# A change to a kernel

A Trainium2 kernel in raw Bass. Each change is traced through the code before it is run; then its result is given, and at the end why.

## The inputs

From the reference program:

~~~python
D_MODEL = 1024
BATCH = 1
SEQ = 128
DEPTH = 2
DEC_BATCH = 1
DEC_SEQ = 1024
PAST_LEN = 128
GRID_W = 64
EPS = 1e-6
CHUNK = 64
Q_BLOCK = 128
MLA_HEADS = 4
Q_LORA = 256
KV_LORA = 128
NOPE_DIM = 64
ROPE_DIM = 32
MLA_V_DIM = 64
ROPE_BASE = 10000.0
MLA_SCALE = (NOPE_DIM + ROPE_DIM) ** -0.5
GLA_HEADS = 4
GLA_DK = 64
GLA_DV = 64
GLA_GATE_RANK = 16
GLA_TAU = 16.0
GDN_HEADS = 8
GDN_DK = 64
GDN_DV = 64
CONV_W = 3
N_EXPERTS = 16
EXPERT_FF = 1024
EC_CAPACITY = 2
MLA_W = MLA_HEADS * MLA_V_DIM
GLA_QK = GLA_HEADS * GLA_DK
GLA_W = GLA_HEADS * GLA_DV
GDN_QK = GDN_HEADS * GDN_DK
GDN_W = GDN_HEADS * GDN_DV
MIX_W = MLA_W + GLA_W + GDN_W
IN_SIZES = (Q_LORA, KV_LORA, ROPE_DIM,
            GLA_QK, GLA_QK, GLA_W, 2 * GLA_GATE_RANK, GLA_W,
            GDN_QK, GDN_QK, GDN_W, GDN_W, 2 * GDN_HEADS, 2 * GDN_HEADS)
IN_DIM = sum(IN_SIZES)
kernel_name = 'hybrid_mla_gla_gdn_ec_flow_step'
~~~

The reference program's inputs, by name, type and shape:

~~~text
x_prompt: float32 [1, 128, 1024]
x_sample: float32 [1, 1024, 1024]
cache_ckv: float32 [1, 2, 128, 128]
cache_krope: float32 [1, 2, 128, 32]
state_gla: float32 [1, 2, 2, 4, 64, 64]
state_gdn: float32 [1, 2, 2, 8, 64, 64]
c: float32 [1, 1024]
c_ctx: float32 [1024]
w_in: float32 [2, 1024, 3552]
mla_q_norm: float32 [2, 256]
mla_wq_b: float32 [2, 256, 384]
mla_kv_norm: float32 [2, 128]
mla_wkv_b: float32 [2, 128, 512]
gla_wg: float32 [2, 2, 16, 256]
gla_bg: float32 [2, 2, 256]
gla_out_norm: float32 [2, 64]
gdn_conv: float32 [2, 3, 1536]
gdn_a_log: float32 [2, 2, 8]
gdn_dt_bias: float32 [2, 2, 8]
gdn_out_norm: float32 [2, 64]
w_out: float32 [2, 1024, 1024]
w_mod: float32 [2, 1024, 6144]
b_mod: float32 [2, 6144]
sandwich_norms: float32 [2, 4, 1024]
w_router: float32 [2, 1024, 16]
w_e1: float32 [2, 16, 1024, 1024]
w_e3: float32 [2, 16, 1024, 1024]
w_e2: float32 [2, 16, 1024, 1024]
~~~

## The kernel

This version passes the check below. Parts that the changes do not touch are left out, as marked.

~~~python
from contextlib import ExitStack, contextmanager
import numpy as np
import concourse.bass as bass
from concourse import mybir
F32 = mybir.dt.float32
I32 = mybir.dt.int32
U32 = mybir.dt.uint32
ALU = mybir.AluOpType
ACT = mybir.ActivationFunctionType
AX = mybir.AxisListType
P = 128
D = 1024
KD = D // P
DEPTH = 2
SEQ = 128
DEC = 1024
PAST = 128
ROWS = SEQ + DEC
TILES = ROWS // P
# ... lines 20 to 30 left out
GQ = H_GLA * GK
# ... lines 32 to 36 left out
E_N = 16
FF = 1024
KF = FF // P
CAP_S = 2 * DEC // E_N
CAP_P = 2 * SEQ // E_N
CAP = CAP_S + CAP_P
# ... lines 43 to 55 left out
class Stage:
# ... lines 57 to 59 left out
    def sb(self, name, shape, dt=F32):
        return self.ctx.enter_context(self.nc.sbuf_tensor(f"{self.name}_{name}_{self.layer}", shape, dt))
    def ps(self, name, shape, dt=F32):
        return self.ctx.enter_context(self.nc.psum_tensor(f"{self.name}_{name}_{self.layer}", shape, dt))
    def sem(self, name):
        s = self.ctx.enter_context(self.nc.semaphore(f"{self.name}_{name}_{self.layer}"))
        self.sems.append(s)
        if not name.endswith("_steps"):
            self.shared(len(self.sems)).sem_inc(s, 1)
        return s
# ... lines 70 to 77 left out
        st = Stage(nc, name, ctx, layer)
# ... lines 79 to 109 left out
WIDE = 4 * 512
# ... lines 111 to 121 left out
def front(nc, T, B, l):
# ... lines 123 to 145 left out
    with stage(nc, "front", l) as st:
# ... lines 147 to 166 left out
        acc, macc = st.ps("acc", [P, 2, 512]), st.ps("macc", [P, 512])
        tr = st.ps("tr", [P, 5, 512])
# ... lines 169 to 172 left out
        gate = flat(keysT)[:, 3 * D:5 * D].rearrange("p (c d) -> p c d", c=2)
        ygain = flat(out)[:, 0:D]
        taps = xflat.rearrange("p (s j t c) -> p s j t c", s=2, j=3, t=3)
        xhat = flat(keysT)[:, 0:3 * D].rearrange("p (s d) -> p s d", s=3)
        sq = flat(values)[:, 0:2 * D].rearrange("p (s d) -> p s d", s=2)
        ksq = flat(out)[:, D:D + 4 * KVL].rearrange("p (t c) -> p t c", t=4)
        turned = tr[:, 0:4, :].rearrange("p (s b) (k c) -> p s (b k) c", s=2, c=P)
# ... lines 180 to 189 left out
        w_in, w_used = ([st.sem(f"{x}{s}") for s in range(2)] for x in ("w_in", "w_used"))
# ... lines 191 to 199 left out
        mixed, conv_done, sq_done, hss_done, hrs_done, y_done = (st.sem(x) for x in (
# ... lines 201 to 208 left out
        with st.block() as block:
            @block.sync
            def _(sp):
# ... lines 212 to 228 left out
                def store_mod(n):
                    sp.wait_ge(row_done, 4 * (n - own_rows) + 5)
                    for q in range(4):
                        c = n * WIDE + q * 512
                        dst = T["mod"][:, c:c + 512] if n < 3 else T["mod_next"][:, q * 512:(q + 1) * 512]
# ... lines 234 to 241 left out
                def load_wide(i):
# ... lines 243 to 245 left out
                    if n < 3:
                        src = wmod[:, k, n * WIDE:(n + 1) * WIDE]
                    else:
                        src = T["w_mod"][l + 1].rearrange("(k p) n -> p k n", p=P)[:, k, 0:WIDE]
# ... lines 250 to 274 left out
                def store_conv(i):
# ... lines 276 to 280 left out
                    dst = T["qkv"][3 * g * P:(3 * g + 3) * P, p * 512:(p + 1) * 512].rearrange("(t p) c -> p t c", p=P)
# ... lines 282 to 813 left out
CH = 64
GROUPS = 5
KEYS_W = 10 * P
def scan(nc, T, B, l):
    H, G, PR = H_GDN, H_GLA, H_GDN // 2
    chunks = [2, 4, 4, 4, 4]
    first = [0, 2, 6, 10, 14]
# ... lines 821 to 838 left out
    with stage(nc, "scan", l) as st:
# ... lines 840 to 853 left out
        RD = st.sb("RD", [P, 2, 4, 2, PR])
# ... lines 855 to 888 left out
        ident, cumB, strB, m64, dsel = B.ident, B.masks[:, 2, :], B.masks[:, 3, :], B.half_mask, B.dsel
# ... lines 890 to 906 left out
        half = lambda i: slice(i * CH, (i + 1) * CH)
        quad = lambda i: slice(i * 32, (i + 1) * 32)
        before, after = [quad(0), quad(3)], [quad(1), quad(2)]
# ... lines 910 to 913 left out
        with st.block() as block:
            @block.sync
            def _(sp):
                def rows(name, d, at, n, c0, c1):
# ... lines 918 to 920 left out
                    src = T[name][r:r + n, c0:c1].rearrange("(m t) c -> t m c", t=CH)
                    return src[:, ::-1, :] if d else src
                def load_gates(g):
# ... lines 924 to 926 left out
                    for d in range(2):
                        dst = lambda x: x[half(d), g % 2, 0:chunks[g] * H].rearrange("p (m h) -> p m h", h=H)
# ... lines 929 to 937 left out
                def load_v(g):
                    if g > 1:
                        sp.wait_ge(av_p, first[g - 1] + 1)
                    for d in range(2):
                        dst = v[half(d), g % 2, 0:chunks[g]].rearrange("p m h e -> p m (h e)")
# ... lines 943 to 949 left out
                def store_gdn(g, m):
                    c = first[g] + m
                    sp.wait_ge(o_v, c + 2)
                    for d in range(2):
                        dst = rows("scan_b" if d else "scan_f", d, c * CH, CH, GQ, 768)
                        sp.dma_start(dst[:, 0, :], od[half(d), c % 2].rearrange("p h e -> p (h e)")).then_inc(od_out[c % 2], 16)
                def store_gla(h):
                    sp.wait_ge(sg_v, 2 * h + 3)
                    for d in range(2):
                        dst = rows("scan_b" if d else "scan_f", d, h * P, P, 0, GQ)
# ... lines 960 to 1385 left out
            def _(act):
# ... lines 1387 to 1392 left out
                def turned(g, i, which, made, done):
# ... lines 1394 to 1456 left out
                def scores(n):
# ... lines 1458 to 1468 left out
                    if n < UNITS:
                        parts = key_parts(n)
                        for c, (at, size) in enumerate(parts):
                            i = turn["scores", n, c]
                            act.wait_ge(made, i + 2)
                            ins = act.activation(prob[:, n % 2, at:at + size], ring[:, i % 2, 0:size], ACT.Copy)
# ... lines 1475 to 1632 left out
            def _(dve):
                own, step = dsem, Steps()
                def state_gates(g):
                    dve.wait_ge(gate_in[g % 2], 64 * (g // 2) + 65)
                    for d in range(2):
                        src = la[half(d), g % 2, 0:chunks[g] * H].rearrange("p (m r a) -> p a m r", r=PR, a=2)
                        for a in range(2):
                            ins = dve.tensor_copy(RD[half(d), a, 0:chunks[g], d, :], src[:, a])
# ... lines 1641 to 1707 left out
                def gla_state(h, m):
# ... lines 1709 to 1715 left out
                    dve.tensor_tensor(SG[:, n], SG[:, n], pA[:, 0:2, 2 * m * CH:2 * (m + 1) * CH].rearrange("p d (r e) -> p d r e", e=GK), ALU.add).then_inc(own, step())
# ... lines 1717 to 1723 left out
                def first_latents(j):
# ... lines 1725 to 1735 left out
                    cos, sin = (B.rope[:, t, j, :].unsqueeze(1).to_broadcast([P, H_MLA, ROPE // 2]) for j in range(2))
# ... lines 1737 to 1741 left out
                    dve.tensor_tensor(qa[:, s, :, NOPE + 1:QD:2], qtmp[:, 2], qtmp[:, 3], ALU.add).then_inc(own, step())
                    dve.wait_ge(own, step.n)
                    dve.sem_inc(qa_v, 1)
                def attend(i):
# ... lines 1746 to 1749 left out
                    if n < UNITS:
                        w = P if unit(n)[1] == 0 else 9 * P
                        c = slice(n % 2, n % 2 + 1)
                        if n >= 2:
                            dve.wait_ge(exp_a, n)
                        dve.tensor_reduce(top[:, c], prob[:, n % 2, 0:w], AX.X, ALU.max).then_inc(own, step())
                        dve.wait_ge(own, step.n)
                        dve.tensor_scalar(mx[:, c], top[:, c], -MLA_SCALE, None, ALU.mult).then_inc(max_v, 1)
                    if 1 <= n <= UNITS:
                        c = slice((n - 1) % 2, (n - 1) % 2 + 1)
# ... lines 1760 to 1871 left out
def mixer_output(nc, T, B, l):
    W3 = 768
    NH = W3 // GK
    with stage(nc, "mixer", l) as st:
        wout = st.sb("wout", [P, KD, D])
        wr = st.sb("wr", [P, KD, E_N])
        gain = st.sb("gain", [P, 2, GK])
        gate, ygain = st.sb("gate", [P, 2, D]), st.sb("ygain", [P, D])
        o = st.sb("o", [P, 2, D])
# ... lines 1881 to 1883 left out
        oT, xT = st.sb("oT", [P, 2, KD, P]), st.sb("xT", [P, 2, KD, P])
        sq = st.sb("sq", [P, 2, D])
        branch = st.sb("branch", [P, D])
        xhat = st.sb("xhat", [P, 2, D])
        mx, den = st.sb("mx", [P, 2]), st.sb("den", [P, 2])
        ex = st.sb("ex", [P, 2, E_N])
        af = st.sb("af", [P, 2, E_N + 2])
        affT = st.sb("affT", [E_N + 2, ROWS])
        acc, ring = st.ps("acc", [P, 2, D]), st.ps("ring", [P, 2, 4, P])
        lg, at = st.ps("lg", [P, 512]), st.ps("at", [P, 512])
        c_in, w_in, r_in, gate_in = (st.sem(x) for x in ("c_in", "w_in", "r_in", "gate_in"))
# ... lines 1895 to 1904 left out
        with st.block() as block:
            @block.sync
            def _(sp):
                def load(t):
# ... lines 1909 to 1912 left out
                    for dst, src in ((o[:, s, 0:256], T["mla_out"][r:r + P, :]), (o[:, s, 256:], T["scan_f"][r:r + P, :]), (ob[:, s], T["scan_b"][r:r + P, :]),
                                     (z[:, s, 0:GQ], T["proj"][q:q + P, C_GZ:C_DQ]), (z[:, s, GQ:], T["proj"][q:q + P, C_DZ:C_DB])):
                        sp.dma_start(dst, src).then_inc(t_in[s], 16)
                load(0)
                wo = T["w_out"][l].rearrange("(k p) n -> p k n", p=P)
                for k in range(0, KD, 2):
                    sp.dma_start(wout[:, k:k + 2], wo[:, k:k + 2]).then_inc(w_in, 16)
                load(1)
                for c in range(2):
                    sp.dma_start(gate[:, c, :], T["mod"][c, 2 * D:3 * D].partition_broadcast(P)).then_inc(gate_in, 16)
# ... lines 1923 to 1930 left out
                for t in range(0, TILES):
                    if t >= 0:
                        sp.wait_ge(xhat_v, t + 2)
                        sp.dma_start(T["xhat"][t * P:(t + 1) * P, :], xhat[:, t % 2]).then_inc(stored[t % 2], 16)
# ... lines 1935 to 1942 left out
            def _(pool):
                own, step = psem, Steps()
                pool.memset(power[:], -0.5).then_inc(own, step())
                def head_scales(t):
                    if has(t):
                        pool.wait_ge(heads_v, t + 2)
                        r = ss[:, t % 2]
                        pool.tensor_scalar(r, r, GK * EPS, None, ALU.add).then_inc(own, step())
                        pool.wait_ge(own, step.n)
                        pool.tensor_tensor(r, r, power[:], ALU.pow).then_inc(heads_p, 1)
                def row_scale(t, i, done, scaled):
                    if has(t):
                        pool.wait_ge(done, t + 2)
                        r = rs[:, t % 2, i:i + 1]
                        pool.tensor_scalar(r, r, D * EPS, None, ALU.add).then_inc(own, step())
# ... lines 1958 to 1964 left out
            def _(act):
                act.dma_start(gain[:, 0, :], T["gla_out_norm"][l].partition_broadcast(P)).then_inc(c_in, 16)
                act.dma_start(gain[:, 1, :], T["gdn_out_norm"][l].partition_broadcast(P)).then_inc(c_in, 16)
                def branch_square(t):
                    act.wait_ge(y_p, t + 2)
                    act.activation(sq[:, 0], acc[:, t % 2], ACT.Square, accum_out=rs[:, t % 2, 0:1]).then_inc(y_a, 1)
                for t in range(-3, TILES + 2):
# ... lines 1972 to 1979 left out
                    if has(t - 2):
                        act.wait_ge(mx_v, t - 2 + 2)
                        act.activation(ex[:, s], lg[:, 0:E_N], ACT.Exp, bias=mx[:, s:s + 1], accum_out=den[:, s:s + 1]).then_inc(ex_a, 1)
                    if has(t + 3):
                        if t + 3 >= 2:
                            act.wait_ge(y_p, t + 1 + 2)
                        for i in range(2):
                            act.wait_ge(o_p, 2 * (t + 3) + i + 2)
                            act.activation(oT[:, 1 - s, 4 * i:4 * i + 4], ring[:, i], ACT.Copy).then_inc(oT_a, 1)
            @block.tensor
            def _(pe):
                def turn_o(t):
                    pe.wait_ge(o_v, t + 2)
                    for i in range(2):
# ... lines 1994 to 1997 left out
                        for k in range(4):
                            c = (4 * i + k) * P
                            mm = pe.transpose(ring[:, i, k, :], o[:, t % 2, c:c + P], B.ident)
                        mm.then_inc(o_p, 1)
                def turn_x(t):
                    pe.wait_ge(xhat_v, t + 2)
                    for i in range(2):
# ... lines 2005 to 2008 left out
                        for k in range(4):
                            c = (4 * i + k) * P
                            mm = pe.transpose(ring[:, i, k, :], xhat[:, t % 2, c:c + P], B.ident)
                        mm.then_inc(x_p, 1)
                def project(t):
                    pe.wait_ge(oT_a, 2 * t + 3)
                    if t == 0:
                        pe.wait_ge(w_in, 65)
                    if t >= 2:
                        pe.wait_ge(acc_v, t)
                    for n in range(2):
                        for k in range(KD):
                            mm = pe.matmul(acc[:, t % 2, n * 512:(n + 1) * 512], oT[:, t % 2, k, :], wout[:, k, n * 512:(n + 1) * 512], start=k == 0, stop=k == KD - 1)
                    mm.then_inc(y_p, 1)
                def route(t):
# ... lines 2024 to 2027 left out
                    for k in range(KD):
                        mm = pe.matmul(lg[:, 0:E_N], xT[:, t % 2, k, :], wr[:, k, :], start=k == 0, stop=k == KD - 1)
                    mm.then_inc(lg_p, 1)
                def turn_affinity(t):
                    pe.wait_ge(af_v, t + 2)
                    pe.wait_ge(at_v, t + 1)
                    pe.transpose(at[0:E_N + 2, 0:P], af[:, t % 2], B.ident).then_inc(at_p, 1)
# ... lines 2035 to 2048 left out
            def _(dve):
                own, step = dsem, Steps()
                dve.memset(af[:], 0.0).then_inc(own, step())
                def head_sums(t):
# ... lines 2053 to 2055 left out
                    dve.tensor_tensor(m, m, ob[:, s], ALU.add).then_inc(own, step())
# ... lines 2057 to 2059 left out
                    dve.tensor_reduce(ss[:, s], ob[:, s].rearrange("p (h e) -> p h e", e=GK), AX.X, ALU.add).then_inc(heads_v, 1)
                    dve.tensor_tensor(m, m, z[:, s], ALU.mult).then_inc(own, step())
                def head_norms(t):
# ... lines 2063 to 2065 left out
                    dve.tensor_tensor(mh[:, 0:H_GLA], mh[:, 0:H_GLA], gain[:, 0:1, :].to_broadcast([P, H_GLA, GK]), ALU.mult).then_inc(own, step())
                    dve.tensor_tensor(mh[:, H_GLA:], mh[:, H_GLA:], gain[:, 1:2, :].to_broadcast([P, H_GDN, GK]), ALU.mult).then_inc(own, step())
                    dve.wait_ge(own, step.n)
                    dve.wait_ge(heads_p, t + 2)
                    dve.tensor_tensor(mh, mh, ss[:, s].unsqueeze(2).to_broadcast([P, NH, GK]), ALU.mult).then_inc(o_v, 1)
                def modulate(t):
# ... lines 2072 to 2074 left out
                    for i in range(2):
                        dve.wait_ge(x_p, 2 * t + i + 2)
                        for k in range(4 * i, 4 * i + 4):
                            ins = dve.tensor_scalar(xT[:, t % 2, k, :], ring[:, i, k % 4, :], B.scale[:, c, 1, k:k + 1], B.shift[:, c, 1, k:k + 1], ALU.mult, ALU.add)
                        ins.then_inc(xT_v, 1)
                def residual(t):
                    s = t % 2
                    if t == 0:
                        dve.wait_ge(gate_in, 49)
                        for c in range(2):
                            dve.scalar_tensor_tensor(gate[:, c, :], gate[:, c, :], float(D) ** 0.5, ygain[:], ALU.mult, ALU.mult).then_inc(own, step())
# ... lines 2086 to 2091 left out
                    dve.scalar_tensor_tensor(branch[:], acc[:, s], rs[:, s, 0:1], gate[:, 1 if t else 0, :], ALU.mult, ALU.mult).then_inc(acc_v, 1)
                    dve.wait_ge(acc_v, t + 2)
                    dve.tensor_tensor(B.x[:, t, :], B.x[:, t, :], branch[:], ALU.add).then_inc(x_v, 1)
                def normalise(t):
# ... lines 2096 to 2100 left out
                    dve.tensor_scalar(xhat[:, s], B.x[:, t, :], rs[:, s, 1:2], float(D) ** 0.5, ALU.mult, ALU.mult).then_inc(xhat_v, 1)
                def largest(t):
                    s = t % 2
                    dve.wait_ge(lg_p, t + 2)
                    dve.tensor_reduce(mx[:, s:s + 1], lg[:, 0:E_N], AX.X, ALU.max).then_inc(own, step())
                    dve.wait_ge(own, step.n)
                    dve.tensor_scalar(mx[:, s:s + 1], mx[:, s:s + 1], -1.0, None, ALU.mult).then_inc(mx_v, 1)
                def affinity(t):
# ... lines 2109 to 2114 left out
                    dve.tensor_scalar(af[:, s, 0:E_N], ex[:, s], den[:, s:s + 1], None, ALU.mult).then_inc(af_v, 1)
                    dve.wait_ge(af_v, t + 2)
                    dve.tensor_copy(B.aff[:, t, :], af[:, s]).then_inc(own, step())
                for t in range(-3, TILES + 4):
# ... lines 2119 to 2122 left out
                    if t == -3:
                        dve.wait_ge(c_in, 33)
                        dve.tensor_scalar(gain[:], gain[:], float(GK) ** 0.5, None, ALU.mult).then_inc(own, step())
# ... lines 2126 to 2129 left out
                    if has(t + 3):
                        head_norms(t + 3)
                    if has(t - 2):
                        largest(t - 2)
                    if has(t - 2):
                        affinity(t - 2)
                    if has(t - 3):
# ... lines 2137 to 2175 stand in the diff
        with st.block() as block:
            @block.sync
            def _(sp):
# ... lines 2179 to 2192 stand in the diff
                sp.wait_ge(row_in, 16 * (E_N + 2) + 1)
            @block.gpsimd
# ... lines 2195 to 2209 stand in the diff
                gather()
                pool.wait_ge(cleared, 16 * TILES + 1)
                def body(e, s, first):
                    pool.wait_ge(turned, e + 2)
                    pool.wait_ge(idx_done, e + 3)
                    pool.sem_inc(passed, 1)
                    gather()
                    if not first:
                        scatter(e - 1)
                turns(pool, body)
                scatter(E_N - 1)
                pool.wait_ge(gathered, l * ((E_N + 1) * 32) + (E_N + 1) * 32)
            @block.tensor
            def _(pe):
                def turn_x(e):
# ... lines 2225 to 2279 stand in the diff
                            turn_x(e + 1)
# ... lines 2281 to 2291 stand in the diff
                for t in range(TILES):
                    act.dma_start(T["moe"][t * P:(t + 1) * P, :], ye[:]).then_inc(cleared, 16)
                def body(e, s, first):
                    for j in range(KF):
                        act.wait_ge(h_prod, e * KF + j + 2)
# ... lines 2297 to 2303 stand in the diff
                    ins.then_inc(yT_done, 1)
                turns(act, body)
            @block.vector
# ... lines 2307 to 2313 stand in the diff
                    lo, hi = (0, SEQ) if t == 0 else (SEQ, ROWS)
                    a, b = t * P, (t + 1) * P
                    dve.wait_ge(own, step.n)
                    if a > lo:
                        dve.tensor_scalar(junk[:, 0:a - lo], row[:, lo:a], mine, 0.0, ALU.is_ge, ALU.add, accum_out=counts[:, t, 0:1]).then_inc(own, step())
                    dve.tensor_scalar(junk[:, a - lo:hi - lo], row[:, a:hi], mine, 0.0, ALU.is_gt, ALU.add, accum_out=counts[:, t, 1:2]).then_inc(own, step())
                    dve.wait_ge(own, step.n)
                    dve.scalar_tensor_tensor(junk[:, 0:P], row[:, a:b], mine, later[:], ALU.is_equal, ALU.mult, accum_out=counts[:, t, 2:3]).then_inc(own, step())
                def rank_start(e):
                    dve.wait_ge(row_in, 33)
                    dve.tensor_copy(pair[:, :, 1], B.aff[:, :, e]).then_inc(own, step())
                def rank_end():
                    dve.wait_ge(own, step.n)
                    dve.tensor_reduce(rank[:], counts[:], AX.X, ALU.add).then_inc(own, step())
                    dve.wait_ge(own, step.n)
# ... lines 2329 to 2344 stand in the diff
                def modulate(e, s):
# ... lines 2346 to 2367 stand in the diff
                for t in range(4):
                    rank_tile(t)
                modulate(0, 0)
                for t in range(4, TILES):
                    rank_tile(t)
                rank_end()
                dve.wait_ge(cleared, 16 * TILES + 1)
                dve.wait_ge(own, step.n)
                dve.sem_clear(own)
                step.restart()
                def body(e, s, first):
                    for j in range(KF):
                        b = j % 2
                        dve.wait_ge(silu_done, e * KF + j + 2)
# ... lines 2382 to 2415 stand in the diff
    pool_adds = lambda t: sum(u in by_pool for u in range(t + 1))
    with stage(nc, "last", l) as st:
        y = st.sb("y", [P, TILES, D])
        sq = st.sb("sq", [P, 2, D])
        yss, power = st.sb("yss", [P, TILES]), st.sb("power", [P, 1])
        gate, ygain = st.sb("gate", [P, 2, D]), st.sb("ygain", [P, D])
        gate_in, squared, yrs_l, scaled_v, added_l, added_v, stored = (st.sem(x) for x in (
# ... lines 2423 to 2425 left out
        with st.block() as block:
            @block.sync
            def _(sp):
                sp.dma_start(y[:, 0], T["moe"][0:P, :]).then_inc(moe_in[0], 16)
                for c in range(2):
                    sp.dma_start(gate[:, c, :], T["mod"][c, 5 * D:6 * D].partition_broadcast(P)).then_inc(gate_in, 16)
                sp.dma_start(ygain[:], T["sandwich_norms"][l, 3].partition_broadcast(P)).then_inc(gate_in, 16)
                for t in range(1, TILES):
                    sp.dma_start(y[:, t], T["moe"][t * P:(t + 1) * P, :]).then_inc(moe_in[t], 16)
                for t in range(TILES):
# ... lines 2436 to 2439 left out
                    dst = T["y_sample"][0][(t - 1) * P:t * P, :] if t else T["y_prompt"][0]
                    sp.dma_start(dst, B.x[:, t, :]).then_inc(stored, 16)
# ... lines 2442 to 2450 left out
            def _(pool):
                own, step = psem, Steps()
                pool.memset(power[:], -0.5).then_inc(own, step())
                for t in range(TILES + 1):
                    if t < TILES:
                        pool.wait_ge(squared, t + 2)
                        pool.tensor_scalar(yss[:, t:t + 1], yss[:, t:t + 1], D * EPS, None, ALU.add).then_inc(own, step())
                        pool.wait_ge(own, step.n)
                        pool.tensor_tensor(yss[:, t:t + 1], yss[:, t:t + 1], power[:], ALU.pow).then_inc(yrs_l, 1)
                    if t - 1 in by_pool:
                        pool.wait_ge(scaled_v, t - 1 + 2)
                        pool.tensor_tensor(B.x[:, t - 1, :], B.x[:, t - 1, :], y[:, t - 1], ALU.add).then_inc(added_l, 1)
            @block.vector
            def _(dve):
                own, step = dsem, Steps()
                dve.wait_ge(gate_in, 49)
                for t in range(TILES):
                    if t < 2:
                        dve.scalar_tensor_tensor(gate[:, t, :], gate[:, t, :], float(D) ** 0.5, ygain[:], ALU.mult, ALU.mult).then_inc(own, step())
                        dve.wait_ge(own, step.n)
                    dve.wait_ge(yrs_l, t + 2)
                    dve.scalar_tensor_tensor(y[:, t], y[:, t], yss[:, t:t + 1], gate[:, 1 if t else 0, :], ALU.mult, ALU.mult).then_inc(scaled_v, 1)
                    if t not in by_pool:
                        dve.wait_ge(scaled_v, t + 2)
                        dve.tensor_tensor(B.x[:, t, :], B.x[:, t, :], y[:, t], ALU.add).then_inc(added_v, 1)
class Buffers:
    pass
def host_constants():
    j, i = np.arange(P)[:, None], np.arange(P)[None, :]
    up_b = (j >= i).astype(np.float32)
    same = j // CH == i // CH
    masks = np.stack([np.eye(P, dtype=np.float32), up_b, (same & np.where(j < CH, j <= i, j >= i)).astype(np.float32),
                      (same & np.where(j < CH, j > i, j < i)).astype(np.float32)], 1)
    half = ROPE // 2
    freqs = (ROPE_BASE ** (-np.arange(0, half, 2, dtype=np.float32) / half)).astype(np.float32)
    t = np.arange(DEC)
    row, col = (t // GRID_W).astype(np.float32), (t % GRID_W).astype(np.float32)
    ang = np.concatenate([row[:, None] * freqs, col[:, None] * freqs], -1)
# ... lines 2489 to 2499 stand in the diff
        ("new_gdn", (1, DEPTH, 2, H_GDN, GK, GK))]
SCRATCH = [("mod", (2, 6 * D)), ("mod_next", (2, 2 * D)), ("xs", (ROWS, D)), ("proj", (ROWS + 3, IN_DIM)), ("qkv", (ROWS, 3 * DQ)), ("gates", (ROWS, 32)),
           ("gla_la", (ROWS, 2 * GQ)), ("mla_out", (ROWS, 256)), ("keys", (H_MLA, P, 10 * P)), ("vals", (H_MLA, P, 10 * VD)), ("qT", (H_MLA, P, ROWS)), ("scan_f", (ROWS, 768)), ("scan_b", (ROWS, 768)),
           ("xhat", (ROWS, D)), ("affT", (E_N + 2, ROWS)), ("moe", (ROWS, D))]
def build(nc, T, last_stage=99):
    with ExitStack() as ctx:
        B = Buffers()
        sb = lambda n, s: ctx.enter_context(nc.sbuf_tensor(n, s, F32))
        B.gathered = ctx.enter_context(nc.semaphore("gathered"))
        B.scattered = ctx.enter_context(nc.semaphore("scattered"))
        B.x = sb("x_res", [P, TILES, D])
# ... lines 2511 to 2519 stand in the diff
        B.scale = sb("scale", [P, 2, 2, KD])
        B.shift = sb("shift", [P, 2, 2, KD])
        B.qss = sb("qss", [P, TILES])
        B.aff = sb("aff", [P, TILES, E_N + 2])
        ctx.enter_context(nc.allow_non_contiguous_dma(reason="small tables are turned on the way in"))
        load_constants(nc, T, B)
# ... lines 2526 to 2535 left out
def kernel(**inputs):
# ... lines 2537 to 2539 left out
    arrays, T = {}, {}
    for name, a in {**inputs, **host_constants()}.items():
        arrays[f"in_{name}"] = np.ascontiguousarray(a)
        T[name] = nc.dram_tensor(f"in_{name}", arrays[f"in_{name}"].shape, F32, kind="ExternalInput").ap()
    for name, shape in OUTS:
        T[name] = nc.dram_tensor(f"out_{name}", shape, F32, kind="ExternalOutput").ap()
    for name, shape in SCRATCH:
        T[name] = nc.dram_tensor(f"scratch_{name}", shape, F32, kind="Internal").ap()
# ... lines 2548 to 2550 left out
~~~

## The check

Each version is built for the chip and then run in the instruction-level simulator with its race detector on. The run must end, and the outputs must be finite and agree with the reference within bounds. A version can fail by a data race, a semaphore race, a deadlock, NaN or inf, wrong values, a read of memory that it has not written, or a refusal by the build. The simulator fills memory that was never written with NaN and refuses most reads of bytes that still belong to an earlier tile. The race detector takes semaphore waits and drains, with what follows from them, as order. Queue order serves between TensorE's matmuls and transposes, except in the row-tile case below; on another engine it does not order a compute instruction's write after an earlier compute instruction's read, whatever the distance. It also counts as data races, when nothing orders them, two engines on one PSUM bank and 32-partition quadrant, reads included; two matmuls from different row tiles of one tiling mode into one bank and quadrant; and two Pool instructions in which different Q7 cores both read or both write the same 16 partitions, the cores being counted from each operand's start partition. A wait on an engine's compute instruction covers its earlier compute instructions. Most reads of SBUF or PSUM bytes last written under another tensor's name are refused, padding included.

## Change 1, to the kernel above

~~~diff
--- before.py
+++ after.py
@@ -2137,39 +2137,48 @@
                         dve.wait_ge(at_p, t - 3 + 2)
                         dve.tensor_copy(affT[:, (t - 3) * P:(t - 2) * P], at[0:E_N + 2, 0:P]).then_inc(at_v, 1)
 def experts(nc, T, B, l):
-    RING = 4
-    PER = KF // RING
+    RING = 3
+    WIDTH = 2
+    PER = KF // WIDTH
     PER_BANK = 512 // CAP
     with stage(nc, "ffn", l) as st:
-        w1, w3, w2 = (st.sb(x, [P, RING, KD, P]) for x in ("w1", "w3", "w2"))
-        xe, xp = st.sb("xe", [P, D]), st.sb("xp", [CAP_P, D])
+        w1, w3 = (st.sb(x, [P, RING, KD, WIDTH * P]) for x in ("w1", "w3"))
+        w2 = st.sb("w2", [P, RING, WIDTH, D])
+        xe, xp = st.sb("xe", [P, D]), st.sb("xp", [P, P])
         g_idx, s_idx = st.sb("g_idx", [P, 2], I32), st.sb("s_idx", [P, 2], I32)
         xT = st.sb("xT", [P, 2, KD, CAP])
         en = st.sb("en", [P, 2, CAP])
         hT = st.sb("hT", [P, 2, CAP])
         yT = st.sb("yT", [P, KD, CAP])
-        ye, yp = st.sb("ye", [P, D]), st.sb("yp", [CAP_P, D])
+        ye, yp = st.sb("ye", [P, D]), st.sb("yp", [P, P])
         row, row0 = st.sb("row", [P, ROWS]), st.sb("row0", [P, ROWS])
         junk = st.sb("junk", [P, DEC])
         counts = st.sb("counts", [P, TILES, 3])
         rank = st.sb("rank", [P, TILES])
         sel = st.sb("sel", [P, TILES, P])
-        pair = st.sb("pair", [P, TILES, 2])
+        pair = st.sb("pair", [P, TILES, 32])
+        found = st.sb("found", [P, 2 * P])
         later = st.sb("later", [P, P])
-        token, gate = st.sb("token", [P, 2, E_N + 2]), st.sb("gate", [P, 2, E_N + 2])
+        picks = st.sb("picks", [P, E_N + 2, 4])
         acc, hb = st.ps("acc", [P, 3, 512]), st.ps("hb", [P, 2, 512])
         tr, trp = st.ps("tr", [P, D]), st.ps("trp", [P, 512])
-        slot_s, slot_p = trp[:, 0:2], trp[0:CAP_P, 2:4]
+        xpT, ypT = trp[:, 0:P], trp[:, P:2 * P]
+        found_s, found_p = trp[:, 2 * P:3 * P], trp[0:32, 3 * P:4 * P]
+        slot_s, slot_p = trp[:, 2 * P:3 * P], trp[:, 3 * P:3 * P + 32]
         w_in = [st.sem(f"w_in{i}") for i in range(RING)]
         w_used = [st.sem(f"w_used{i}") for i in range(RING)]
         idx_done, turned, xT_done, h_prod, silu_done, h_done, yT_done = (
             st.sem(x) for x in ("idx_done", "turned", "xT_done", "h_prod", "silu_done", "h_done", "yT_done"))
         y_turned, y_done, rows_added, passed = (st.sem(x) for x in ("y_turned", "y_done", "rows_added", "passed"))
-        half_done = st.sem("half_done")
-        row_in, ranked, sel_done, picked = (st.sem(x) for x in ("row_in", "ranked", "sel_done", "picked"))
+        row_in, ranked, sel_done, summed, copied, picked = (st.sem(x) for x in ("row_in", "ranked", "sel_done", "summed", "copied", "picked"))
         zeroed, cleared, dsem = st.sem("zeroed"), st.sem("cleared"), st.sem("dve_steps")
         gathered, scattered = B.gathered, B.scattered
         part = lambda c: acc[:, c // PER_BANK, (c % PER_BANK) * CAP:(c % PER_BANK + 1) * CAP]
+        pieces = lambda name: T[name].rearrange("r (k c) -> (r k) c", c=P)
+        def slot_of(e, j):
+            return (e * PER + j // WIDTH) % RING
+        def fills(e, j):
+            return (e * PER + j // WIDTH) // RING
         def turns(eng, body):
             for e in range(E_N):
                 body(e, e % 2, e == 0)
@@ -2179,14 +2188,14 @@
                 for e, to in enumerate((row0, row)):
                     sp.dma_start(to[:], T["affT"][e:e + 1, :].to_broadcast([P, ROWS])).then_inc(row_in, 16)
                 def body(e, s, first):
-                    for j in range(KF):
-                        r = j % RING
-                        c = slice(j * P, (j + 1) * P)
-                        sp.wait_ge(w_used[r], e * PER + j // RING + 1)
-                        sp.dma_start(w1[:, r], T["w_e1"][l, bass.ds(e, 1), :, c].rearrange("a (k p) n -> p (a k) n", p=P)).then_inc(w_in[r], 16)
-                        sp.dma_start(w3[:, r], T["w_e3"][l, bass.ds(e, 1), :, c].rearrange("a (k p) n -> p (a k) n", p=P)).then_inc(w_in[r], 16)
-                        sp.dma_start(w2[:, r].rearrange("p k n -> p (k n)"), T["w_e2"][l, bass.ds(e, 1), c, :].rearrange("a p n -> p (a n)")).then_inc(w_in[r], 16)
-                        if j == 1:
+                    for j in range(0, KF, WIDTH):
+                        r = slot_of(e, j)
+                        c = slice(j * P, (j + WIDTH) * P)
+                        sp.wait_ge(w_used[r], fills(e, j) + 1)
+                        sp.dma_start(w1[:, r], T["w_e1"][l, e, :, c].rearrange("(k p) n -> p k n", p=P)).then_inc(w_in[r], 16)
+                        sp.dma_start(w3[:, r], T["w_e3"][l, e, :, c].rearrange("(k p) n -> p k n", p=P)).then_inc(w_in[r], 16)
+                        sp.dma_start(w2[:, r], T["w_e2"][l, e, c, :].rearrange("(a p) n -> p a n", p=P)).then_inc(w_in[r], 16)
+                        if j == 0:
                             sp.wait_ge(ranked, e + 3)
                             sp.dma_start(row[:], T["affT"][bass.ds(e + 2, 1), :].to_broadcast([P, ROWS])).then_inc(row_in, 16)
                 turns(sp, body)
@@ -2195,15 +2204,15 @@
             def _(pool):
                 pool.memset(ye[:], 0.0).then_inc(zeroed, 1)
                 def gather():
-                    for dst, n, k in ((xe, P, 0), (xp, CAP_P, 1)):
-                        at = bass.IndirectOffsetOnAxis(ap=g_idx[0:n, k:k + 1].bitcast(U32), axis=0)
-                        pool.indirect_dma_start(dst[:], None, T["xhat"], at).then_inc(gathered, 16)
+                    for dst, src, k in ((xe, T["xhat"], 0), (xp, pieces("xhat"), 1)):
+                        at = bass.IndirectOffsetOnAxis(ap=g_idx[:, k:k + 1].bitcast(U32), axis=0)
+                        pool.indirect_dma_start(dst[:], None, src, at).then_inc(gathered, 16)
                 def scatter(e):
                     pool.wait_ge(y_done, e + 2)
                     pool.sem_inc(passed, 1)
-                    for src, n, k in ((ye, P, 0), (yp, CAP_P, 1)):
-                        at = bass.IndirectOffsetOnAxis(ap=s_idx[0:n, k:k + 1].bitcast(U32), axis=0)
-                        pool.indirect_dma_start(T["moe"], at, src[:], None, compute_op=ALU.add).then_inc(scattered, 16)
+                    for src, dst, k in ((ye, T["moe"], 0), (yp, pieces("moe"), 1)):
+                        at = bass.IndirectOffsetOnAxis(ap=s_idx[:, k:k + 1].bitcast(U32), axis=0)
+                        pool.indirect_dma_start(dst, at, src[:], None, compute_op=ALU.add).then_inc(scattered, 16)
                     pool.wait_ge(scattered, l * (E_N * 32) + (e * 32 + 32))
                     pool.sem_inc(rows_added, 1)
                 pool.wait_ge(idx_done, 2)
@@ -2225,55 +2234,54 @@
                     pe.wait_ge(gathered, l * ((E_N + 1) * 32) + (e * 32 + 32))
                     for k in range(KD):
                         pe.transpose(tr[:, k * P:(k + 1) * P], xe[:, k * P:(k + 1) * P], B.ident)
+                    pe.transpose(xpT, xp[:], B.ident).then_inc(turned, 1)
+                def turn_y(e):
+                    pe.wait_ge(yT_done, e * 2 + 3)
                     for k in range(KD):
-                        mm = pe.transpose(trp[:, k * CAP_P:(k + 1) * CAP_P], xp[:, k * P:(k + 1) * P], B.ident[0:CAP_P, 0:CAP_P])
-                    mm.then_inc(turned, 1)
-                def turn_y(e, half):
-                    if half == 0:
-                        pe.wait_ge(yT_done, e * 2 + 3)
-                        for k in range(KD):
-                            pe.transpose(tr[:, k * P:(k + 1) * P], yT[:, k, 0:CAP_S], B.ident)
-                    else:
-                        pe.wait_ge(half_done, e + 2)
-                    for k in range(4):
-                        mm = pe.transpose(trp[0:CAP_P, k * P:(k + 1) * P], yT[:, 4 * half + k, CAP_S:], B.ident)
-                    mm.then_inc(y_turned, 1)
-                def pick(e):
+                        pe.transpose(tr[:, k * P:(k + 1) * P], yT[:, k, 0:CAP_S], B.ident)
+                    pe.transpose(ypT, yT[:, :, CAP_S:], B.ident).then_inc(y_turned, 1)
+                def sum_picks(e):
                     pe.wait_ge(sel_done, e + 2)
                     for t in range(1, TILES):
-                        pe.matmul(slot_s, sel[:, t, :], pair[:, t, :], start=t == 1, stop=t == TILES - 1)
-                    pe.matmul(slot_p, sel[:, 0, 0:CAP_P], pair[:, 0, :], start=True, stop=True).then_inc(picked, 1)
-                pick(0)
+                        q = (t - 1) % 4
+                        pe.matmul(trp[32 * q:32 * q + 32, 2 * P:3 * P], pair[:, t, :], sel[:, t, :], start=t <= 4, stop=t > 4)
+                    pe.matmul(found_p, pair[:, 0, :], sel[:, 0, 0:CAP_P].unsqueeze(1).to_broadcast([P, KD, CAP_P]), start=True, stop=True).then_inc(summed, 1)
+                def turn_picks(e):
+                    pe.wait_ge(copied, e + 2)
+                    pe.transpose(slot_s, found[:, 0:P], B.ident)
+                    pe.transpose(slot_p, found[0:32, P:2 * P], B.ident[0:32, 0:32]).then_inc(picked, 1)
+                sum_picks(0)
+                turn_picks(0)
                 turn_x(0)
                 def body(e, s, first):
                     def up_products(j):
-                        r, b = j % RING, j % 2
-                        pe.wait_ge(w_in[r], (e * PER + j // RING) * 48 + 49)
+                        r, b, c = slot_of(e, j), j % 2, (j % WIDTH) * P
+                        if j % WIDTH == 0:
+                            pe.wait_ge(w_in[r], fills(e, j) * 48 + 49)
                         if j >= 2:
                             pe.wait_ge(h_done, e * KF + j)
                         for i, w in enumerate((w1, w3)):
                             for k in range(KD):
-                                mm = pe.matmul(hb[:, b, i * CAP:(i + 1) * CAP], w[:, r, k, :], xT[:, s, k, :], start=k == 0, stop=k == KD - 1)
+                                mm = pe.matmul(hb[:, b, i * CAP:(i + 1) * CAP], w[:, r, k, c:c + P], xT[:, s, k, :], start=k == 0, stop=k == KD - 1)
                         mm.then_inc(h_prod, 1)
                     def down_products(j):
-                        r, b = j % RING, j % 2
+                        r, b = slot_of(e, j), j % 2
                         pe.wait_ge(h_done, e * KF + j + 2)
                         for c in range(KD):
-                            mm = pe.matmul(part(c), w2[:, r, c, :], hT[:, b, :], start=j == 0 and c % PER_BANK == 0,
+                            mm = pe.matmul(part(c), w2[:, r, j % WIDTH, c * P:(c + 1) * P], hT[:, b, :], start=j == 0 and c % PER_BANK == 0,
                                            stop=j == KF - 1, skip_group_check=True)
-                        mm.then_inc(w_used[r], 1)
+                        if j % WIDTH == WIDTH - 1:
+                            mm.then_inc(w_used[r], 1)
                     pe.wait_ge(xT_done, e + 2)
                     up_products(0)
                     if not first:
-                        turn_y(e - 1, 0)
+                        turn_y(e - 1)
                     up_products(1)
                     if first:
-                        pick(1)
-                    else:
-                        pe.wait_ge(yT_done, e * 2 + 1)
+                        sum_picks(1)
                     down_products(0)
-                    if not first:
-                        turn_y(e - 1, 1)
+                    if first:
+                        turn_picks(1)
                     for j in range(2, KF):
                         if j == 6:
                             pe.wait_ge(y_done, e + 1)
@@ -2281,11 +2289,11 @@
                         up_products(j)
                         down_products(j - 1)
                     pe.wait_ge(xT_done, e + 3)
-                    pick(e + 2)
+                    sum_picks(e + 2)
                     down_products(KF - 1)
+                    turn_picks(e + 2)
                 turns(pe, body)
-                turn_y(E_N - 1, 0)
-                turn_y(E_N - 1, 1)
+                turn_y(E_N - 1)
             @block.scalar
             def _(act):
                 act.wait_ge(zeroed, 2)
@@ -2297,7 +2305,7 @@
                         if not (first and j < 2):
                             act.wait_ge(h_done, e * KF + j)
                         act.activation(en[:, j % 2], hb[:, j % 2, 0:CAP], ACT.Silu).then_inc(silu_done, 1)
-                    act.wait_ge(w_used[RING - 1], e * PER + PER + 1)
+                    act.wait_ge(w_used[slot_of(e, KF - 1)], fills(e, KF - 1) + 2)
                     for b in (1, 2):
                         n = min(PER_BANK, KD - b * PER_BANK)
                         ins = act.activation(yT[:, b * PER_BANK:b * PER_BANK + n, :].rearrange("p k n -> p (k n)"), acc[:, b, 0:n * CAP], ACT.Copy)
@@ -2307,7 +2315,9 @@
             def _(dve):
                 own, step = dsem, Steps()
                 dve.memset(counts[:], 0.0).then_inc(own, step())
+                dve.memset(pair[:], 0.0).then_inc(own, step())
                 dve.tensor_tensor(later[:], B.masks[:, 1, :], B.ident, ALU.subtract).then_inc(own, step())
+                dve.wait_ge(own, step.n)
                 dve.tensor_copy(pair[:, :, 0], B.ids[:, 0:TILES]).then_inc(own, step())
                 def rank_tile(t, row=row):
                     mine = pair[:, t, 1:2]
@@ -2329,16 +2339,22 @@
                     dve.sem_inc(ranked, 1)
                     slots = B.ids[:, TILES:TILES + P].unsqueeze(1).to_broadcast([P, TILES, P])
                     dve.tensor_tensor(sel[:], slots, rank[:].unsqueeze(2).to_broadcast([P, TILES, P]), ALU.is_equal).then_inc(sel_done, 1)
+                def copy_picks(e):
+                    dve.wait_ge(summed, e + 2)
+                    dve.tensor_copy(found[:, 0:P], found_s).then_inc(own, step())
+                    dve.tensor_copy(found[0:32, P:2 * P], found_p).then_inc(own, step())
+                    dve.wait_ge(own, step.n)
+                    dve.sem_inc(copied, 1)
                 def rank_picked(e):
                     dve.wait_ge(picked, e + 2)
-                    for src, n, k in ((slot_s, P, 0), (slot_p, CAP_P, 1)):
-                        dve.tensor_copy(token[0:n, k, bass.ds(e, 1)], src[:, 0:1]).then_inc(own, step())
-                        dve.tensor_copy(gate[0:n, k, bass.ds(e, 1)], src[:, 1:2]).then_inc(own, step())
+                    by_slot = slot_s.rearrange("p (q c) -> p c q", c=32)
+                    dve.tensor_reduce(picks[:, e, 0:2], by_slot[:, 0:2, :], AX.X, ALU.add).then_inc(own, step())
+                    dve.tensor_scalar(picks[:, e, 2:3], slot_p[:, 0:1], float(KD), B.piece, ALU.mult, ALU.add).then_inc(own, step())
+                    dve.tensor_copy(picks[:, e, 3:4], slot_p[:, 1:2]).then_inc(own, step())
                 def index(idx, e, signal):
                     if step.count:
                         dve.wait_ge(own, step.n)
-                    dve.tensor_copy(idx[:, 0:1], token[:, 0, bass.ds(e, 1)]).then_inc(own, step())
-                    dve.tensor_copy(idx[0:CAP_P, 1:2], token[0:CAP_P, 1, bass.ds(e, 1)]).then_inc(own, step())
+                    dve.tensor_copy(idx[:], picks[:, e, 0:4:2]).then_inc(own, step())
                     dve.wait_ge(own, step.n)
                     if signal:
                         dve.sem_inc(signal, 1)
@@ -2346,22 +2362,22 @@
                     dve.wait_ge(turned, e + 2)
                     for k in range(KD):
                         dve.tensor_scalar(xT[:, s, k, 0:CAP_S], tr[:, k * P:(k + 1) * P], B.scale[:, 1, 1, k:k + 1], B.shift[:, 1, 1, k:k + 1], ALU.mult, ALU.add).then_inc(own, step())
-                    tp = trp[:, 0:KD * CAP_P].rearrange("p (k n) -> p k n", n=CAP_P)
+                    tp = xpT.rearrange("p (k n) -> p k n", n=CAP_P)
                     sc, sh = (a[:, 0, 1, :].unsqueeze(2).to_broadcast([P, KD, CAP_P]) for a in (B.scale, B.shift))
                     dve.tensor_tensor(xT[:, s, :, CAP_S:], tp, sc, ALU.mult).then_inc(own, step())
                     dve.wait_ge(own, step.n)
                     dve.tensor_tensor(xT[:, s, :, CAP_S:], xT[:, s, :, CAP_S:], sh, ALU.add).then_inc(xT_done, 1)
-                def output(e, half):
-                    dve.wait_ge(y_turned, e * 2 + half + 2)
-                    if half == 0:
-                        dve.tensor_scalar(ye[:], tr[:], gate[:, 0, bass.ds(e, 1)], None, ALU.mult).then_inc(own, step())
-                    dve.tensor_scalar(yp[:, half * 512:(half + 1) * 512], trp[0:CAP_P, :], gate[0:CAP_P, 1, bass.ds(e, 1)], None, ALU.mult).then_inc(own, step())
-                    dve.wait_ge(own, step.n)
-                    dve.sem_inc(half_done if half == 0 else y_done, 1)
+                def output(e):
+                    dve.wait_ge(y_turned, e + 2)
+                    dve.tensor_scalar(ye[:], tr[:], picks[:, e, 1:2], None, ALU.mult).then_inc(own, step())
+                    dve.tensor_scalar(yp[:], ypT, picks[:, e, 3:4], None, ALU.mult).then_inc(own, step())
+                    dve.wait_ge(own, step.n)
+                    dve.sem_inc(y_done, 1)
                 rank_start(0)
                 for t in range(TILES):
                     rank_tile(t, row0)
                 rank_end()
+                copy_picks(0)
                 rank_picked(0)
                 index(g_idx, 0, idx_done)
                 rank_start(1)
@@ -2382,34 +2398,34 @@
                         dve.tensor_tensor(hT[:, b, :], en[:, b], hb[:, b, CAP:2 * CAP], ALU.mult).then_inc(h_done, 1)
                         if j == 0:
                             if first:
+                                copy_picks(1)
                                 rank_picked(1)
                             dve.tensor_copy(pair[:, :, 1], B.aff[:, :, e + 2]).then_inc(own, step())
                             index(g_idx, e + 1, idx_done)
                             if not first:
                                 dve.wait_ge(rows_added, e)
                                 index(s_idx, e - 1, None)
-                                output(e - 1, 0)
+                                output(e - 1)
                             dve.wait_ge(row_in, e * 16 + 49)
-                        if j == 1 and not first:
-                            output(e - 1, 1)
                         if j == 5:
                             modulate(e + 1, 1 - s)
                         if j == 6:
                             rank_end()
                         for t in ((), (0, 1), (2, 3), (4, 5), (6, 7), (8,), (), ())[j]:
                             rank_tile(t)
+                    copy_picks(e + 2)
+                    dve.wait_ge(w_used[slot_of(e, KF - 1)], fills(e, KF - 1) + 2)
+                    dve.tensor_copy(yT[:, 0:PER_BANK, :].rearrange("p k n -> p (k n)"), acc[:, 0, 0:PER_BANK * CAP]).then_inc(own, step())
+                    dve.wait_ge(own, step.n)
+                    dve.sem_inc(yT_done, 1)
                     rank_picked(e + 2)
-                    dve.wait_ge(w_used[RING - 1], e * PER + PER + 1)
-                    dve.tensor_copy(yT[:, 0:PER_BANK, :].rearrange("p k n -> p (k n)"), acc[:, 0, 0:PER_BANK * CAP]).then_inc(own, step())
                     dve.wait_ge(own, step.n)
                     dve.sem_clear(own)
                     step.restart()
-                    dve.sem_inc(yT_done, 1)
                 turns(dve, body)
                 dve.wait_ge(rows_added, E_N)
                 index(s_idx, E_N - 1, None)
-                output(E_N - 1, 0)
-                output(E_N - 1, 1)
+                output(E_N - 1)
 def last_residual(nc, T, B):
     l = DEPTH - 1
     by_pool = (2, 4, 6, 8)
@@ -2489,11 +2505,12 @@
     rope = np.stack([np.cos(ang), np.sin(ang)], 1).astype(np.float32)
     rope = np.concatenate([np.stack([np.ones((P, half)), np.zeros((P, half))], 1).astype(np.float32), rope])
     rope = np.ascontiguousarray(rope.reshape(TILES, P, 2, half).transpose(1, 0, 2, 3))
-    ids = np.zeros((P, TILES + P + 2 + CH), np.float32)
+    ids = np.zeros((P, TILES + P + 2 + CH + 1), np.float32)
     ids[:, :TILES] = np.arange(ROWS).reshape(TILES, P).T
     ids[:, TILES:TILES + P] = np.arange(P)[None, :]
     ids[:, TILES + P:TILES + P + 2] = np.arange(P)[:, None] // CH == np.arange(2)[None, :]
-    ids[:, TILES + P + 2:] = np.where(j < CH, j <= np.arange(CH), j - CH >= np.arange(CH))
+    ids[:, TILES + P + 2:TILES + P + 2 + CH] = np.where(j < CH, j <= np.arange(CH), j - CH >= np.arange(CH))
+    ids[:, -1] = np.arange(P) // CAP_P
     return {"masks": masks, "rope": rope, "ids": ids}
 OUTS = [("y_prompt", (1, SEQ, D)), ("y_sample", (1, DEC, D)), ("new_ckv", (1, DEPTH, SEQ, KVL)),
         ("new_krope", (1, DEPTH, SEQ, ROPE)), ("new_gla", (1, DEPTH, 2, H_GLA, GK, GK)),
@@ -2511,9 +2528,10 @@
         B.masks = sb("masks_sb", [P, 4, P])
         B.ident = B.masks[:, 0, :]
         B.rope = sb("rope_sb", [P, TILES, 2, ROPE // 2])
-        B.ids = sb("ids_sb", [P, TILES + P + 2 + CH])
+        B.ids = sb("ids_sb", [P, TILES + P + 2 + CH + 1])
         B.dsel = B.ids[:, TILES + P:TILES + P + 2]
-        B.half_mask = B.ids[:, TILES + P + 2:]
+        B.half_mask = B.ids[:, TILES + P + 2:TILES + P + 2 + CH]
+        B.piece = B.ids[:, TILES + P + 2 + CH:]
         B.zero = sb("zero", [P, 32])
         B.ones = sb("ones", [P, P])
         B.eps = sb("eps", [P, 1])
~~~

### Trace

1. Hunks in order, facts only.
   - Buffers: RING becomes 3 and WIDTH 2. `w1`, `w3` and `w2` are reshaped, and `xp`/`yp` become [P, P]. `pair` widens to 32 columns. `found` and `picks` are new, replacing `token`/`gate`. Bank `trp` is cut into `xpT` 0:128, `ypT` 128:256, found/slot_s 256:384, found_p 384:512 and slot_p 384:416.
   - Semaphores: `half_done` goes; `summed` and `copied` arrive.
   - SP: four double-width fills per expert.
   - Pool: `xp`/`yp` move as 128 pieces of 128 columns.
   - PE: `turn_y` is one part, `pick` splits into `sum_picks` and `turn_picks`, and one `yT_done` wait goes.
   - ACT: the `w_used` target is new.
   - DVE: `pair` memset, `copy_picks`, a new `rank_picked`, `output` in one part, and the tail of `body` reordered.
   - Host: `ids` gains a column, read as `B.piece`.

2. Ring arithmetic. `slot_of(e, j)` is (4e + j//2) % 3. Expert 0 uses fills 0 to 3: slots 0, 1, 2, 0, with `fills` 0, 0, 0, 1. SP waits `w_used[r]` at `fills + 1`: the first trip needs 1, which the initial increment gives, and the second fill of slot 0 needs 2, given by `down_products(1)`. PE waits `w_in[r]` at 49, then 97. Expert 15's last fill is number 63: slot 0, `fills` 21, so the end wait is 23 = 1 + 22 uses. A middle trip, e=7 with j=4, is fill 30: slot 0, `fills` 10, SP waits for 11. The counts close.

3. Space. The three weight buffers take 3 × 24,576 bytes per partition against 3 × 16,384. All "ffn" buffers come to about 120 KB and the printed global ones to about 42 KB, far under the roughly 208 KiB usable. PSUM is acc 3, hb 2, tr 2, trp 1: eight banks.

4. Selection values. With t = 1..8 and q = (t-1) % 4, t=1 and t=5 share partitions 0:32. `start=t <= 4` begins each quadrant once. Could one start wipe another's partial sum? The Trainium skill's PSUM page limits the clear to the quadrants written, so quadrants stay apart. `found_p` then starts in quadrant 0, after t=5 has finished there; only bits are cleared, so the data stays. `pair` columns 2 to 31 come from the memset, and a `wait_ge(own, step.n)` precedes the id copy. After the turn, `by_slot[:, 0:2, :]` sums columns c, 32+c, 64+c and 96+c: token and gate. Values agree.

5. Prompt pieces. CAP_P is 16. The broadcast `[P, KD, CAP_P]` puts slot n of piece k on partition 16k+n. `slot_p * 8 + B.piece` with `np.arange(P) // CAP_P` gives row 8·token + k of `(r k) c`, the matching piece. `xpT` rearranged `p (k n)` feeds `xT[:, s, k, CAP_S + n]`. `ypT` from `yT[:, :, CAP_S:]` has the same order, so the scatter goes home with distinct indices. Index columns `0:4:2` are 0 and 2; gates are 1 and 3. The multi-dimensional PE operands each cover 128 columns; no printed line refuses them.

6. New buffer `found`. `copy_picks(1)` writes what `turn_picks(0)` read. Its wait `summed >= 3` is met by `sum_picks(1)`, issued on PE after `turn_picks(0)`, and that wait covers earlier PE instructions. The write of `found[0:32, P:2*P]` is followed by an `own` wait before `copied`. Partitions 32:128 of that part are never read. Closed.

7. Output order. In body e, DVE waits `rows_added >= e` (scatter e-2 finished), then writes `s_idx`, `ye` and `yp`. `y_turned >= e + 1` is met by 1 + e turns. PE waits `y_done >= e + 1` at j=6 before `turn_x(e + 1)` reuses `tr` and `trp`. Does removing the `yT_done` wait before `down_products(0)` expose `acc`? For e ≥ 1, `turn_y(e - 1)` waits `yT_done >= 2e + 1` earlier on the same queue. Closed.

8. Deadlock at the tail: PE issues `sum_picks(e + 2)`, `down_products(7)`, then `turn_picks` waiting for `copied`. DVE runs `copy_picks` (needs only `summed`), then waits for the last `w_used`, which `down_products(7)` gives before `turn_picks`. `rank_picked` then waits for `picked`. No cycle.

9. Bank `trp` across the body boundary, e=0. DVE: `copy_picks(2)`, the `yT` copy, `dve.sem_inc(yT_done, 1)`, then `rank_picked(2)`, whose `tensor_reduce` reads `slot_s` and whose next two operations read `slot_p`. PE: `turn_picks(2)` increments `picked`; then body 1 waits `xT_done >= 3` (already met by `modulate(1)`) and runs `up_products(0)`, which waits only for `w_in` since j < 2. Next comes `turn_y(0)`, which waits `yT_done >= 3` and writes `ypT`.

10. Can `turn_y(0)` write while `rank_picked(2)` reads? `yT_done` reaches 3 from 1 by one ACT and one DVE increment, and the DVE increment stands before `rank_picked(2)`. The old tail had `rank_picked(e + 2)` and its `own` wait before that increment. The new `own` wait after `rank_picked` leads only to `sem_clear(own)`; PE never waits on it. `picked` orders PE before DVE, not the reverse. The next PE wait that covers these reads is `h_done` in `down_products(0)`, after `turn_y`.

11. Address check: `ypT` is columns 128:256 over all 128 partitions; `slot_s` is 256:384 and `slot_p` 384:416 over the same partitions. The bytes are disjoint, but all lie in the one 2 KiB bank. The PSUM page says that a TensorE write and a VectorE read on one bank and quadrant collide even at disjoint columns. The check counts this as a race.

12. Earlier boundaries. In the prologue, `turn_x(0)` waits for `gathered`, which follows `idx_done` and hence `rank_picked(0)`. `rank_picked(1)` in body 0 is likewise ahead of `turn_x(1)`. So the first exposed pair is at the body 0 to 1 boundary, recurring each later expert.

13. Weighing: values, counts and space hold. The missing order of step 10 is there whatever the timing, and nothing found would stop the run sooner. The forecast is a data race on PSUM bank `trp` between `turn_y(0)` on PE and `rank_picked(2)` on DVE.

Verdict before the run: it fails with a data race (chance of passing: 6 in 100).

### Result

The version was refused by the build.

~~~text
AssertionError: matmul: the stationary operand (lhsT) lowers to [[1152, 128], [144, 8], [1, 16]], which must be a [K, M] pattern with exactly one free dimension (got 3 dims including the partition dim); slice or rearrange lhsT so its free dims merge (the compiler back end: "RHS AP can only have one free dimension")
  line 2295, in _: turns(pe, body)
  line 2184, in turns: body(e, e % 2, e == 0)
  line 2278, in body: turn_y(e - 1)
  line 2242, in turn_y: pe.transpose(ypT, yT[:, :, CAP_S:], B.ident).then_inc(y_turned, 1)
~~~

## Trying a fix

The build refuses `pe.transpose(ypT, yT[:, :, CAP_S:], B.ident)`: its stationary operand has two free dimensions, [144, 8] and [1, 16]. A row of `yT` holds eight blocks of CAP = 144 columns, and the slice keeps the last 16 of each, so stride 144 cannot merge with a run of 16. The new one-part `turn_y` set this off; step 5 let it through. `xp[:]` and `found` merge, and the broadcast of `sel` is the moving operand. Eight separate turns would need outputs at partitions 16k, off the column tiles. A repair must supply 128 adjacent columns: ACT and DVE can each copy their prompt columns from `acc` into a packed buffer. Behind the refusal stands the race of steps 9 to 11, so `yT_done` must again follow `rank_picked(e + 2)`.

~~~diff
--- before.py
+++ after.py
@@ -2151,4 +2151,5 @@
         hT = st.sb("hT", [P, 2, CAP])
         yT = st.sb("yT", [P, KD, CAP])
+        yTp = st.sb("yTp", [P, KD, CAP_P])
         ye, yp = st.sb("ye", [P, D]), st.sb("yp", [P, P])
         row, row0 = st.sb("row", [P, ROWS]), st.sb("row0", [P, ROWS])
@@ -2240,5 +2241,5 @@
                     for k in range(KD):
                         pe.transpose(tr[:, k * P:(k + 1) * P], yT[:, k, 0:CAP_S], B.ident)
-                    pe.transpose(ypT, yT[:, :, CAP_S:], B.ident).then_inc(y_turned, 1)
+                    pe.transpose(ypT, yTp[:].rearrange("p k n -> p (k n)"), B.ident).then_inc(y_turned, 1)
                 def sum_picks(e):
                     pe.wait_ge(sel_done, e + 2)
@@ -2309,5 +2310,6 @@
                     for b in (1, 2):
                         n = min(PER_BANK, KD - b * PER_BANK)
-                        ins = act.activation(yT[:, b * PER_BANK:b * PER_BANK + n, :].rearrange("p k n -> p (k n)"), acc[:, b, 0:n * CAP], ACT.Copy)
+                        act.activation(yT[:, b * PER_BANK:b * PER_BANK + n, :].rearrange("p k n -> p (k n)"), acc[:, b, 0:n * CAP], ACT.Copy)
+                        ins = act.activation(yTp[:, b * PER_BANK:b * PER_BANK + n, :], acc[:, b, 0:n * CAP].rearrange("p (k n) -> p k n", n=CAP)[:, :, CAP_S:], ACT.Copy)
                     ins.then_inc(yT_done, 1)
                 turns(act, body)
@@ -2417,10 +2419,10 @@
                     dve.wait_ge(w_used[slot_of(e, KF - 1)], fills(e, KF - 1) + 2)
                     dve.tensor_copy(yT[:, 0:PER_BANK, :].rearrange("p k n -> p (k n)"), acc[:, 0, 0:PER_BANK * CAP]).then_inc(own, step())
-                    dve.wait_ge(own, step.n)
-                    dve.sem_inc(yT_done, 1)
+                    dve.tensor_copy(yTp[:, 0:PER_BANK, :], acc[:, 0, 0:PER_BANK * CAP].rearrange("p (k n) -> p k n", n=CAP)[:, :, CAP_S:]).then_inc(own, step())
                     rank_picked(e + 2)
                     dve.wait_ge(own, step.n)
                     dve.sem_clear(own)
                     step.restart()
+                    dve.sem_inc(yT_done, 1)
                 turns(dve, body)
                 dve.wait_ge(rows_added, E_N)
~~~

`yTp` merges to one free dimension of 128 and costs 512 bytes per partition. Both engines write it after the last `w_used`, which follows the earlier `turn_y`, and before `yT_done`, so PE reads finished data. With `yT_done` behind `rank_picked(e + 2)`, the bank `trp` is free when `turn_y` writes; `turn_picks` needs only `copied`, so no cycle forms. The vector and scalar parts of the change were not yet built, and a further refusal there is the main risk. Chance of passing: 80 in 100.

The patched version passed the check.

The run confirms that the four hunks together pass the check (the patched version was not run on a chip). The packed operand cures the refusal. No run tested the moved `yT_done` increment alone, so the race stays unproven. Signalling after `rank_picked(e + 2)` gives up the early signal, and prompt columns are still written to `yT`, unread. "must supply 128 adjacent columns" is too strict: one constant step also leaves one free dimension.

## Why change 1 failed

The deciding rule, here without `perf_mode=DoubleRow`, comes from the message: a stationary operand may have exactly one free dimension, so a pattern's free dimensions have to merge, whatever their total count. Before the change each prompt transpose took `yT[:, 4 * half + k, CAP_S:]`, one run. For the race behind it, the Trainium skill's PSUM page has the rule: a TensorE write and a VectorE read of one bank and quadrant have to be ordered, even at disjoint columns.

On a chip. The build refuses this version, so no program exists and nothing reaches a chip.

The trace in hindsight. Step 5 went wrong. It wrote "The multi-dimensional PE operands each cover 128 columns; no printed line refuses them", which counted elements and took the absence of a printed refusal for legality. It did not ask which operand is stationary or write out its pattern. The Trainium skill's TensorE page gives a transpose as `in.T @ identity` and a matmul as `lhsT.T @ rhs`, so the data is the stationary side. The broadcast `sel` operand of `sum_picks` is the moving one, and the patched version keeps it.

Steps 9 to 11 found a second fault, which the build never let run: `yT_done` signalled before `rank_picked(e + 2)` had read bank `trp`. No run shows that race. The patched version does not have it, because the increment now follows those reads and their wait. Step 13 forecast this later fault, although a refusal by the build precedes any run.

To carry over. When a matmul without `perf_mode=DoubleRow` or a transpose is given a new operand, write out the [step, count] pattern of the stationary operand, which in a transpose is the data, and check that its free dimensions merge into one. A run of several but not all adjacent inner columns under a kept outer dimension of more than one, such as `yT[:, :, CAP_S:]`, does not.
